# A change to a kernel

A Trainium2 kernel in raw Bass for eight cores. Each change is traced through the code before it is run; then its result is given, and at the end why.

## The inputs

From the reference program:

~~~python
D_MODEL = 1024
BATCH = 32
SEQ = 2048
DEPTH = 1
HEAD_DIM = 64
N_HEADS = D_MODEL // HEAD_DIM
N_HEADS_NA = N_HEADS // 2
N_HEADS_DIL = N_HEADS - N_HEADS_NA
GRID_W = 64
NA_ROWS_MAX = 8
NA_COLS = 16
DIL_PAIRS = ((128, 1), (512, 4), (2048, 16))
ROPE_THETA = 10000.0
N_GROUPS = 4
EXPERTS_PER_GROUP = 8
N_EXPERTS = N_GROUPS * EXPERTS_PER_GROUP
TOP_K_IN_GROUP = 2
D_EXPERT = 512
PLE_DIM = 256
EPS = 1e-6
NEG = -1e30
kernel_name = "hybrid_na_dilated_hiermoe_encoder"
def setup_inputs(seed: int = 0) -> dict:
    key = jax.random.key(seed)
    ks = jax.random.split(key, 23)
    f32 = jnp.float32
    D = D_MODEL
    na_w = N_HEADS_NA * HEAD_DIM
    dil_w = N_HEADS_DIL * HEAD_DIM
    def nrm(k, shape, sc):
        return sc * jax.random.normal(k, shape, f32)
    def gain(k, shape):
        return 1.0 + 0.05 * jax.random.normal(k, shape, f32)
    return {
        "x": nrm(ks[0], (BATCH, SEQ, D), 1.0),
        "p": nrm(ks[1], (DEPTH, BATCH, SEQ, PLE_DIM), 1.0),
        "g_attn": gain(ks[2], (DEPTH, D)),
        "w_qkv": nrm(ks[3], (DEPTH, D, 3 * D), D ** -0.5),
        "q_norm_na": gain(ks[4], (DEPTH, HEAD_DIM)),
        "k_norm_na": gain(ks[5], (DEPTH, HEAD_DIM)),
        "rpb_na": nrm(ks[6], (DEPTH, N_HEADS_NA, 2 * NA_ROWS_MAX - 1, 2 * NA_COLS - 1), 0.5),
        "q_norm_dil": gain(ks[7], (DEPTH, HEAD_DIM)),
        "k_norm_dil": gain(ks[8], (DEPTH, HEAD_DIM)),
        "g_out_na": gain(ks[9], (DEPTH, na_w)),
        "g_out_dil": gain(ks[10], (DEPTH, dil_w)),
        "w_o": nrm(ks[11], (DEPTH, D, D), D ** -0.5),
        "g_ffn": gain(ks[12], (DEPTH, D)),
        "w_router_group": nrm(ks[13], (DEPTH, D, N_GROUPS), D ** -0.5),
        "b_router_group": nrm(ks[14], (DEPTH, N_GROUPS), 0.01),
        "w_router_expert": nrm(ks[15], (DEPTH, N_GROUPS, D, EXPERTS_PER_GROUP), D ** -0.5),
        "b_router_expert": nrm(ks[16], (DEPTH, N_GROUPS, EXPERTS_PER_GROUP), 0.01),
        "w_exp_gate": nrm(ks[17], (DEPTH, N_EXPERTS, D, D_EXPERT), D ** -0.5),
        "w_exp_up": nrm(ks[18], (DEPTH, N_EXPERTS, D, D_EXPERT), D ** -0.5),
        "w_exp_down": nrm(ks[19], (DEPTH, N_EXPERTS, D_EXPERT, D), D_EXPERT ** -0.5),
        "g_ple": gain(ks[20], (DEPTH, D)),
        "w_ple_gate": nrm(ks[21], (DEPTH, D, D), D ** -0.5),
        "w_ple_proj": nrm(ks[22], (DEPTH, PLE_DIM, D), PLE_DIM ** -0.5),
    }
~~~

## The kernel

This version passes the check below. Parts that the changes do not touch are left out, as marked.

~~~python
# ... lines 1 to 5 stand in the diff
from concourse.bass_utils import run_bass_kernel_spmd
F32 = mybir.dt.float32
BF16 = mybir.dt.bfloat16
U8 = mybir.dt.uint8
I32 = mybir.dt.int32
ALU = mybir.AluOpType
AF = mybir.ActivationFunctionType
AX = mybir.AxisListType
S = 2048
D = 1024
NCH = 16
# ... lines 17 to 19 left out
class Buf:
    __slots__ = ("name", "last_w", "readers", "excl")
    def __init__(self, name="", excl=False):
        self.name = name
        self.last_w = None
        self.readers = []
        self.excl = excl
class Inst:
    __slots__ = ("eng", "fn", "deps", "is_dma", "dsem", "need_inc", "sem", "val", "odeps", "cost")
    def __init__(self, eng, fn, is_dma, dsem):
        self.eng = eng
        self.fn = fn
        self.deps = []
        self.is_dma = is_dma
        self.dsem = dsem
# ... lines 35 to 37 left out
        self.odeps = []
        self.cost = None
class DmaSem:
    def __init__(self, name, group=False, free=False):
        self.name = name
        self.free = free
# ... lines 44 to 49 stand in the diff
        self.nc = nc
        self.E = {"pe": nc.tensor, "act": nc.scalar, "dve": nc.vector, "pool": nc.gpsimd, "sp": nc.sync}
        self.insts = []
        self.dsems = []
# ... lines 54 to 56 left out
        self.bar_pending = set()
    def dma_sem(self, name, group=False, free=False):
        s = DmaSem(name, group, free)
        self.dsems.append(s)
        return s
    def barrier(self):
        carry = list(self.bar_deps) if self.bar_pending else []
        self.bar_deps = list(self.last.values()) + list(self.dmas_since) + carry
        self.bar_pending = set(self.ENGS)
        self.dmas_since = []
    def op(self, eng, fn, reads=(), writes=(), dsem=None, indep=False, extra=()):
        ins = Inst(eng, fn, dsem is not None, dsem)
        deps = {}
        xr = [b for b in reads if b.excl]
        if xr:
            writes = list(writes) + xr
        if indep:
            reads_d, writes_d = (), ()
        else:
            reads_d, writes_d = reads, writes
        for b in reads_d:
            if b.last_w is not None:
                deps[id(b.last_w)] = b.last_w
        for b in writes_d:
            if b.last_w is not None:
                deps[id(b.last_w)] = b.last_w
            for r in b.readers:
                deps[id(r)] = r
        if eng in self.bar_pending:
            self.bar_pending.discard(eng)
            for d in self.bar_deps:
                if d.is_dma or d.eng != eng:
                    deps[id(d)] = d
        for d in extra:
            deps[id(d)] = d
        for d in deps.values():
            if d is ins:
                continue
            ins.odeps.append(d)
            if d.eng == "pe" and eng == "pe" and not d.is_dma and dsem is None:
                continue
            ins.deps.append(d)
            d.need_inc = True
        for b in reads:
            b.readers.append(ins)
        for b in writes:
            b.last_w = ins
            b.readers = []
        self.insts.append(ins)
        if ins.is_dma:
            if not dsem.free:
                self.dmas_since.append(ins)
        else:
            self.last[eng] = ins
        return ins
    def reorder(self, i0):
        seg = self.insts[i0:]
        n = len(seg)
# ... lines 115 to 123 stand in the diff
                first[x.eng] = i
            if x.is_dma:
                if id(x.dsem) in lastd:
                    pre.add(lastd[id(x.dsem)])
                lastd[id(x.dsem)] = i
            for p in pre:
                succ[p].append(i)
            npred[i] = len(pre)
        base = {"pe": (0.25, 0.0), "act": (0.4, 0.0), "dve": (0.4, 0.0), "pool": (0.4, 0.0), "sp": (0.35, 0.0)}
        free = {k: 0.0 for k in self.ENGS}
        fut = {k: [] for k in self.ENGS}
        rdy = {k: [] for k in self.ENGS}
# ... lines 136 to 149 stand in the diff
                    s = fut[k][0][0]
                else:
                    continue
                if best is None or s < best[0]:
# ... lines 154 to 161 stand in the diff
                done = s + c + (x.cost or 4.0)
            else:
                c = x.cost or base[k][0]
                done = s + c
            free[k] = s + c
            out.append((s, i))
            for j in succ[i]:
                y = seg[j]
                r = done + (0.06 if y.eng == k and not x.is_dma else 0.22)
                if y.eng == k and not x.is_dma and k == "pe":
                    r = done
                if avail[j] < r:
# ... lines 174 to 180 stand in the diff
            if not x.is_dma:
                self.last[x.eng] = x
    def emit(self, stack, final_wait=()):
        nc = self.nc
        ecount = {k: 0 for k in self.E}
        eepoch = {k: 0 for k in self.E}
        for ins in self.insts:
            if ins.is_dma:
                ins.dsem.count += 16
                ins.sem = ins.dsem
                ins.val = ins.dsem.count
            elif ins.need_inc:
                if ecount[ins.eng] >= SEM_EPOCH:
                    ecount[ins.eng] = 0
                    eepoch[ins.eng] += 1
                ecount[ins.eng] += 1
                ins.sem = (ins.eng, eepoch[ins.eng])
# ... lines 198 to 207 left out
        for ins in self.insts:
            e = self.E[ins.eng]
            need = {}
            for d in ins.deps:
                key = d.sem
                val = d.sem.count if (d.is_dma and d.sem.group) else d.val
                if need.get(key, 0) < val:
                    need[key] = val
            w = waited[ins.eng]
# ... lines 217 to 224 left out
            if ins.is_dma:
                bi.then_inc(ins.dsem.handle, 16)
# ... lines 227 to 231 left out
class Arena:
# ... lines 233 to 235 left out
        self.top = 0
        self.peak = 0
    def alloc(self, shape, dtype):
        isz = 2 if dtype == BF16 else 4
        n = int(np.prod(shape))
        size = (n * isz + 63) // 64 * 64
        off = self.top
        self.last_off = off
        self.top += size
        self.peak = max(self.peak, self.top)
        assert self.top <= self.n, f"SBUF arena overflow {self.top} > {self.n}"
        ap = self.t[:, off:off + n * isz].bitcast(dtype)
        if len(shape) == 2:
            ap = ap.rearrange("p (a b) -> p a b", a=shape[0])
        elif len(shape) == 3:
            ap = ap.rearrange("p (a b c) -> p a b c", a=shape[0], b=shape[1])
        return ap
# ... lines 253 to 296 left out
    return np.stack(tiles, axis=1), tdelta, lists
# ... lines 298 to 309 left out
NT_NA = _NA_TILES.shape[1]
# ... lines 311 to 318 left out
NE_X = 32
# ... lines 320 to 322 left out
def build_program(nseq=4):
    nc = bass.Bass("TRN2", target_bir_lowering=False)
    def din(name, shape):
        return nc.dram_tensor(name, list(shape), F32, kind="ExternalInput").ap()
    x = din("x", [nseq, S, D])
    pin = din("p", [nseq, S, 256])
    g_attn = din("g_attn", [128, 8])
    w_qkv = din("w_qkv", [4, 128, 6144])
    c_vec = din("c_vec", [1, 2112])
    c_wr = din("c_wr", [128, 8 * 36])
    biasG = din("biasG", [8, 128, 7 * 128])
    w_o = din("w_o", [D, D])
    g_ffn = din("g_ffn", [1, D])
# ... lines 336 to 342 stand in the diff
    c_cos = din("c_cos", [S, 32])
    c_sin = din("c_sin", [S, 32])
    c_mx = din("c_mx", [128, 384])
    c_gout = din("c_gout", [128, 8])
    c_gd = din("c_gd", [1, 256])
# ... lines 348 to 353 stand in the diff
    NCK = NTOK // 128
    CAP = NTOK
    RPE = CAP // 128
# ... lines 357 to 365 stand in the diff
    dWo = nc.dram_tensor("dWo", [2, 128, 4096], BF16).ap()
    dEB = nc.dram_tensor("dEB", [8, 128, NT_NA * 128], BF16).ap()
    dRp = nc.dram_tensor("dRp", [NCH, 128, 256], F32).ap()
    dTbl = nc.dram_tensor("dTbl", [2 * 128, 4], I32).ap()
    P = Prog(nc)
    stack = contextlib.ExitStack()
    ARN = 212736
    ar = Arena(nc, stack, ARN)
    AR0 = nc.sbuf_base - ARN
    ps = [stack.enter_context(nc.psum_tensor(f"ps{i}", [128, 512], F32))[:, :] for i in range(8)]
    bPS = [Buf(f"ps{i}", excl=True) for i in range(8)]
    def op(eng, fn, r=(), w=(), dsem=None, indep=False, extra=(), cost=None):
        x = P.op(eng, fn, r, w, dsem, indep, extra)
        x.cost = cost
        return x
# ... lines 381 to 387 left out
    def act(o, i, func, r, w, **kw):
        c = 0.17 + 0.00085 * fe(i) + (0.2 if "accum_out" in kw else 0.0)
        op("act", lambda e: e.activation(out=o, in_=i, func=func, **kw), r, w, cost=c)
    def tt(eng, o, a, b, opx, r, w):
        n = fe(o)
        if eng == "pool":
            c = 0.45 + 0.15 * n
        elif a.dtype == F32 or o.dtype == F32:
            c = 0.14 + 0.00107 * n
        else:
            c = 0.11 + 0.00062 * n
        op(eng, lambda e: e.tensor_tensor(out=o, in0=a, in1=b, op=opx), r, w, cost=c)
    def ts(eng, o, a, s1, s2, op0, op1, r, w):
        c = 0.25 if eng == "pool" else 0.12 + 0.00062 * fe(o)
        if s2 is None:
            op(eng, lambda e: e.tensor_scalar(out=o, in0=a, scalar1=s1, scalar2=None, op0=op0), r, w, cost=c)
        else:
            op(eng, lambda e: e.tensor_scalar(out=o, in0=a, scalar1=s1, scalar2=s2, op0=op0, op1=op1), r, w, cost=c)
    def stt(o, a, sc, b, op0, op1, r, w):
        op("dve", lambda e: e.scalar_tensor_tensor(out=o, in0=a, scalar=sc, in1=b, op0=op0, op1=op1), r, w,
           cost=0.2 + 0.00107 * fe(o))
    def cp(eng, o, i, r, w):
        if eng == "act":
            op("act", lambda e: e.copy(out=o, in_=i), r, w, cost=0.17 + 0.00083 * fe(o))
        else:
            op(eng, lambda e: e.tensor_copy(out=o, in_=i), r, w, cost=0.14 + 0.00107 * fe(o))
    def red(o, i, opx, r, w):
        op("dve", lambda e: e.tensor_reduce(out=o, in_=i, axis=AX.X, op=opx), r, w, cost=0.14 + 0.00106 * fe(i))
    def recip(o, i, r, w):
        op("dve", lambda e: e.reciprocal(out=o, in_=i), r, w, cost=0.15 + 0.0068 * fe(o))
    def dma(eng, o, i, r, w, dsem, indep=False):
        return op(eng, lambda e: e.dma_start(out=o, in_=i), r, w, dsem, indep)
    def gather(o, src_ap, idx, r, w, dsem):
        op("pool", lambda e: e.indirect_dma_start(out=o, out_offset=None, in_=src_ap,
                                                  in_offset=bass.IndirectOffsetOnAxis(ap=idx, axis=0)), r, w, dsem)
    def scatter(dst_ap, i, idx, r, w, dsem):
        op("pool", lambda e: e.indirect_dma_start(out=dst_ap, out_offset=bass.IndirectOffsetOnAxis(ap=idx, axis=0),
                                                  in_=i, in_offset=None), r, w, dsem)
# ... lines 426 to 432 left out
    crow = ar.alloc([264], F32)
    tokw = ar.alloc([2, NCK, 2], I32)
    posE = ar.alloc([2, NCK], F32)
    posI = ar.alloc([2, NCK], I32)
# ... lines 437 to 459 left out
    htmp = [ar.alloc([D], F32) for _ in range(2)]
# ... lines 461 to 466 left out
    ar.top = setup_top
# ... lines 468 to 473 left out
    ar.top = mainA_top
    bC, bTri, bC2 = Buf("consts"), Buf("tri"), Buf("consts2")
    bWp, bWo = Buf("wp"), Buf("wo")
# ... lines 477 to 482 left out
    bEB = [Buf(), Buf()]
    bNf, bQb, bRp, bS8, bRb, bHt = ([Buf(), Buf()] for _ in range(6))
    bBt, bSqT, bHTf, bJ, bL, bRt = (Buf() for _ in range(6))
    bXT = [Buf() for _ in range(3)]
    bCol = [Buf() for _ in range(6)]
    bOT = [[[Buf() for _ in range(4)] for _ in range(4)] for _ in range(2)]
    bPos, bRun, bPosI = Buf("pos"), Buf("run"), Buf("posI")
    bPosS = [Buf() for _ in range(NCK // 4)]
# ... lines 491 to 498 left out
    bDEB = [Buf() for _ in range(8)]
    bDRp = Buf()
    CONST = [bC, bC2]
    sC = P.dma_sem("const", group=True)
    sSc = P.dma_sem("scat", group=True, free=True)
    sCast = P.dma_sem("wcast", group=True, free=True)
    sPz = P.dma_sem("permz")
    sWp = P.dma_sem("wple", group=True, free=True)
    sG3 = P.dma_sem("g3")
    sWp_ = P.dma_sem("wp")
    sWo_ = P.dma_sem("wo")
    sHl = [P.dma_sem(f"hl{i}") for i in range(3)]
    sHs = [P.dma_sem(f"hs{i}") for i in range(3)]
    sVs = [P.dma_sem(f"vs{i}") for i in range(2)]
    sV23 = [P.dma_sem(f"v23{i}") for i in range(2)]
    sEBl = [P.dma_sem(f"ebl{i}") for i in range(2)]
    sRp = [P.dma_sem(f"rp{i}") for i in range(2)]
    sXl_ = [P.dma_sem(f"xa{i}") for i in range(3)]
    sXs = [P.dma_sem(f"xs{i}") for i in range(3)]
    sDh = [P.dma_sem(f"dh{i}") for i in range(2)]
    sSet = [P.dma_sem(f"set{i}") for i in range(4)]
    finals = []
    dma("sp", ident_f, c_ident[:, :], [], [bC], sC, True)
    dma("sp", cidx, c_idx[:, 0:2], [], [bC], sC, True)
    dma("sp", crow, c_row[0:1, :].to_broadcast([128, 264]), [], [bC], sC, True)
    dma("sp", Wr, c_wr.rearrange("p (k j) -> p k j", j=36), [], [bC], sC, True)
    dma("sp", brow, c_vec[0:1, 2048:2084].to_broadcast([128, 36]), [], [bC], sC, True)
    dma("sp", gain_na, c_vec[0:1, 0:512].to_broadcast([128, 512]), [], [bC], sC, True)
    dma("sp", g_ffn_bc, g_ffn[0:1, :].to_broadcast([128, D]), [], [bC], sC, True)
    dma("pool", tri, c_tri[:, :], [], [bTri], P.dma_sem("tri"))
    dma("pool", Mx, c_mx[:, :], [], [bTri], P.dma_sem("mx"))
    op("pool", lambda e: e.memset(ones_b, 1.0), [], [bC2])
    op("pool", lambda e: e.memset(mhalf, -0.5), [], [bC2])
    op("pool", lambda e: e.memset(epsc, EPS), [], [bC2])
    cp("dve", ident_b, ident_f, [bC], [bC2])
    ts("dve", gain_na[:, 0:256], gain_na[:, 0:256], 0.125, None, ALU.mult, None, [bC], [bC2])
    ts("dve", run[:, 0, :], crow[:, 0:32], float(CAP), None, ALU.mult, None, [bC], [bRun])
# ... lines 536 to 547 left out
    def rsqrt(v, n, b, scale=1.0):
# ... lines 549 to 551 left out
    def setup_steps():
        st = []
        ar.top = setup_top
# ... lines 555 to 579 left out
        def rp():
# ... lines 581 to 590 left out
            dma("sp", dRp.rearrange("c p n -> p c n"), tb.rearrange("p c m t j -> p c (m t j)"), [bTb], [bDRp], sSet[3])
        def wo_(g):
            def go():
                for h in range(2):
                    w2 = wf[h][:, 0:4, :].rearrange("p k n -> p (k n)")[:, 0:2048].rearrange("p (k n) -> p k n", k=2)
                    dma("sp", w2, w_o[g * 512 + 256 * h:g * 512 + 256 * h + 256, :].rearrange("(k p) n -> p k n", p=128),
                        [], [bW1[h]], sSet[h])
                    o2 = wb.rearrange("p k n -> p (k n)")[:, 2048 * h:2048 * h + 2048].rearrange("p (k n) -> p k n", k=2)
                    for k in range(2):
                        ts("dve", o2[:, k, :], w2[:, k, :], got[:, 4 * g + 2 * h + k:4 * g + 2 * h + k + 1], None,
                           ALU.mult, None, [bW1[h]] + CONST, [bW2])
                dma("sp", dWo[g], wb.rearrange("p k n -> p (k n)")[:, 0:4096], [bW2], [bDWo[g]], sSet[2])
            return go
        def eb(h):
            def go():
                bt = htmp[0][:, 0:896].rearrange("p (t f) -> p t f", f=128)
                nm = XTn
                e_ = EB[h % 2]
                dma("sp", bt, biasG[h].rearrange("p (t f) -> p t f", f=128), [], [bHt[0]], sSet[0])
                act(bt, bt, AF.Exp, [bHt[0]], [bHt[0]])
                for t in range(NT_NA):
                    pos = 6 - t if t < 7 else t
                    tt("dve", e_[:, pos, :], bt[:, _NA_TDELTA[t], :], nm[:, t, :], ALU.mult, [bHt[0]] + CONST,
                       [bEB[h % 2]])
                dma("sp", dEB[h], e_.rearrange("p t f -> p (t f)"), [bEB[h % 2]], [bDEB[h]], sSet[3])
            return go
        ar.top = setup_top
        XTn = QKT[1].rearrange("p a t -> p (a t)")[:, 0:2 * NT_NA * 128].bitcast(F32).rearrange("p (t f) -> p t f", f=128)
        dma("sp", XTn, c_na.rearrange("p (t f) -> p t f", f=128), [], [bC], sC, True)
# ... lines 620 to 628 stand in the diff
            stmp["zero"] = P.insts[-1]
        wq(0)()
        dma("sp", Wp.rearrange("p k n -> p (k n)"), dWq[0], [bDWq[0]], [bWp], sWp_)
        st += [eb(h) for h in range(8)]
# ... lines 633 to 637 left out
    def load_wp(p):
        dma("sp", Wp.rearrange("p k n -> p (k n)"), dWq[p], [bDWq[p]], [bWp], sWp_)
    def load_wo(g):
        dma("sp", Wo.rearrange("p k n -> p (k n)"), dWo[g], [bDWo[g]], [bWo], sWo_)
    def qkv_steps(s, p, par):
# ... lines 643 to 682 left out
        def post2(c):
# ... lines 684 to 688 left out
            else:
                for t in range(2):
                    v = nf[i][:, 256 * t:256 * t + 256].rearrange("p (h u j) -> p h u j", h=4, u=2)
                    b = Bt[:, 256 * t:256 * t + 256].rearrange("p (h u j) -> p h u j", h=4, u=2)
                    for u in range(2):
                        sg = rope[i][:, 1, t, 32 * u:32 * u + 32].unsqueeze(1).to_broadcast([128, 4, 32])
# ... lines 695 to 735 left out
    def units(p, hl, half):
# ... lines 737 to 803 left out
        for g in groups:
            ms = []
            for it in g:
# ... lines 807 to 813 left out
                base = (1024 // it["st"]) * half
# ... lines 815 to 822 left out
    def attn_steps(s, p, par):
        group = p // 2
# ... lines 825 to 831 left out
        def mk_s(g, n, hl):
# ... lines 833 to 837 left out
            def go():
# ... lines 839 to 855 left out
                e_ = Eb[n % 3]
# ... lines 857 to 913 left out
        base = 0
# ... lines 915 to 952 left out
    def wo_steps(s, g, chunks):
# ... lines 954 to 956 left out
        def load(c):
            dma("sp", XT[c % 3], src[c], [bXM[s * NCH + c]] if g else [], [bXT[c % 3]], sXl_[c % 3])
# ... lines 959 to 1010 left out
        rd = [bL, bRt] + CONST
        wr = [bRt]
# ... lines 1013 to 1096 left out
        for _, i, j in sorted(prog):
            streams[i][0][j]()
    sTb = [P.dma_sem("pg0"), P.dma_sem("pg1"), P.dma_sem("tbw"), P.dma_sem("tbr")]
    sWb = [P.dma_sem(f"wb{i}") for i in range(6)]
    sWi = [P.dma_sem(f"wi{i}") for i in range(NWB)]
    sGa = [P.dma_sem(f"ga{i}") for i in range(4)]
    sY = [P.dma_sem(f"ys{i}") for i in range(3)]
    bTbl, bPermI = Buf("tbl"), Buf("permI")
    bYd = [Buf(f"yd{i}") for i in range(3)]
    WHY = "the table holds indices made by the routing arithmetic, which stay in range for all counts"
    def setup_phase():
        rt = Buf("setup")
        rd = [rt, bRun] + CONST
        wr = [rt]
        eid = crow[:, 0:32]
        cnt = ar.alloc([NE_X], F32)
        T = ar.alloc([NE_X], F32)
        big = ar.alloc([NE_X, RPE], F32)
# ... lines 1115 to 1119 left out
        E = [ar.alloc([NE_X], F32) for _ in range(2)]
        cp("dve", E[0], T, rd, wr)
        cur = 0
        for sh in (1, 2, 4, 8, 16):
# ... lines 1124 to 1128 left out
        Bv = E[1 - cur]
        tt("dve", Bv, Ec, T, ALU.subtract, rd, wr)
        cmp = ar.alloc([2, NE_X], F32)
        cmpm = ar.alloc([2, NE_X], F32)
        tmp = ar.alloc([2, NE_X], F32)
        jc = cidx[:, 0:2]
        jm = ar.alloc([2], F32)
        ts("dve", jm, jc, -1.0, None, ALU.add, None, rd, wr)
        Eb = Ec.unsqueeze(1).to_broadcast([128, 2, NE_X])
        tt("dve", cmp, jc.unsqueeze(2).to_broadcast([128, 2, NE_X]), Eb, ALU.is_ge, rd, wr)
        tt("dve", cmpm, jm.unsqueeze(2).to_broadcast([128, 2, NE_X]), Eb, ALU.is_ge, rd, wr)
        def lookup(o, c3, rowvec):
            tt("dve", tmp, c3, rowvec.unsqueeze(1).to_broadcast([128, 2, NE_X]), ALU.mult, rd, wr)
            red(o, tmp, ALU.add, rd, wr)
        ej, ejm, it, row, tf = (ar.alloc([2], F32) for _ in range(5))
        lookup(ej, cmp, crow[:, 96:128])
# ... lines 1145 to 1151 stand in the diff
        pg = [ar.alloc([128, 2], I32) for _ in range(2)]
        bpg = [Buf(), Buf()]
        dPr = dPerm.rearrange("(r c) o -> r (c o)", c=128)
        scat = [i for i in P.insts if i.dsem is sSc]
        for k in range(2):
            n = min(128, NT - 128 * k)
            if n > 0:
                op("pool", lambda e, k=k, n=n: e.indirect_dma_start(
                    out=pg[k][0:n, :, :].rearrange("p c o -> p (c o)"), out_offset=None, in_=dPr,
                    in_offset=bass.IndirectOffsetOnAxis(ap=rowI[0:n, k:k + 1], axis=0)),
                   rd, [bpg[k]], sTb[k], False, scat[-1:])
        tb = ar.alloc([2, 4], F32)
        tbi = ar.alloc([2, 4], I32)
        tt("dve", tb[:, :, 0], ej, ejm, ALU.not_equal, rd, wr)
        lookup(tf, cmp, crow[:, 160:192])
# ... lines 1167 to 1169 left out
        ts("dve", tb[:, :, 1], tf, float(NWB - 1), None, ALU.add, None, rd, wr)
        lookup(tf, cmp, crow[:, 192:224])
        ts("dve", tb[:, :, 2], tf, 2048.0 * (NWB - 1), None, ALU.add, None, rd, wr)
        lookup(tf, cmp, crow[:, 224:256])
        cp("dve", tb[:, :, 3], tf, rd, wr)
        cp("dve", tbi, tb, rd, wr)
        bT2 = Buf()
        dma("sp", dTbl.rearrange("(k p) f -> p k f", p=128), tbi, [rt], [bT2], sTb[2])
        dma("sp", tblI[0:1, :], dTbl.rearrange("(o j) f -> o (j f)", o=1), [bT2], [bTbl], sTb[3])
        for k in range(2):
            n = min(128, NT - 128 * k)
            if n <= 0:
                continue
            pf = ar.alloc([2, 128], F32)
            cp("dve", pf[0:n, 0, :], pg[k][0:n, :, 0], [bpg[k]], [rt])
# ... lines 1185 to 1216 stand in the diff
        return t[:, :].rearrange("p (a b) -> p a b", a=a)
    def expert_phase(W, bW0, mid):
        hG = [ar.alloc([D], BF16) for _ in range(4)]
        bHg = [Buf() for _ in range(4)]
        hGT = [own(f"hgt{i}", 8, 128) for i in range(2)]
        bHt = [Buf() for _ in range(2)]
# ... lines 1223 to 1228 left out
        Yt = [ar.alloc([D], F32) for _ in range(3)]
        bYt = [Buf() for _ in range(3)]
# ... lines 1231 to 1252 left out
        def free(e, names):
            for nm in names:
                e.free_register(bass.RegisterHandle(nm, e.engine))
        def wmm(o, lhsT, j, k, st, sp, r, w, extra=()):
# ... lines 1257 to 1272 left out
        def gu(j):
# ... lines 1274 to 1281 left out
            for k in range(8):
                wmm(ps[pu][:, :], h[:, k, :], j, 8 + k, k == 0, k == 7, [bHt[j % 2]], [bPS[pu]])
            act(sl[j % 2], ps[pg][:, :], AF.Silu, [bPS[pg]], [bSl[j % 2]])
            stt(av[j % 2], ps[pu][:, :], slotw[:, j:j + 1], sl[j % 2], ALU.mult, ALU.mult,
                [bPS[pu], bSl[j % 2], bPermI], [bAv[j % 2]])
        def ta(j):
            for k in range(4):
                tr(pA[:, k * 128:(k + 1) * 128], av[j % 2][:, k * 128:(k + 1) * 128], ident_b,
                   [bAv[j % 2]] + CONST, [bPS[1]])
            cp("act", aT[j % 2], pA[:, 0:512].rearrange("p (k t) -> p k t", k=4), [bPS[1]], [bAt[j % 2]])
        def dn(j):
            y = Yt[j % 3]
            for db in range(2):
                b = 6 + db
                for f in range(4):
# ... lines 1297 to 1303 stand in the diff
                def fn(e, m=m):
                    i0 = nc.next_id()
                    if m == 0:
                        st["v"] = [nc.values_load(tblI[0:1, 4 * j + i:4 * j + i + 1], engines=[e.engine], min_val=0,
# ... lines 1308 to 1311 left out
                    bi = e.dma_start(out=W[m][:, bass.ds(v[2], 2048)],
                                     in_=dW[m][bass.ds(v[1], 1), :, :].rearrange("o p f -> (o p) f"), cond=v[0])
                    st["t"].extend(temps("SP", i0, nc.next_id(), True))
                    if m == 5:
                        free(e, st["t"])
# ... lines 1317 to 1321 left out
        for j in range(NT + 2):
            if j + 3 < NT:
                g_(j + 3)
            if j < NT:
                gu(j)
            if j + 1 < NT:
                t_(j + 1)
            if 1 <= j <= NT:
                ta(j - 1)
            if j >= 2:
# ... lines 1332 to 1341 stand in the diff
        h3T = [ar.alloc([8, 128], BF16) for _ in range(2)]
        pTb = [ar.alloc([2, 128], BF16) for _ in range(2)]
        sg = [ar.alloc([512], F32) for _ in range(2)]
        ost = [ar.alloc([D], F32) for _ in range(3)]
        junk = ar.alloc([D], BF16)
        sq = [ar.alloc([1], F32) for _ in range(4)]
        bXl = [Buf() for _ in range(NX)]
        bPb = [Buf() for _ in range(3)]
        bOs = [Buf() for _ in range(3)]
        bH3, bH3T, bPTb, bSg = ([Buf(), Buf()] for _ in range(4))
# ... lines 1352 to 1358 stand in the diff
        pflat = pin.rearrange("s t f -> (s t) f")
# ... lines 1360 to 1381 stand in the diff
            for k in range(8):
                tr(pt[:, k * 128:(k + 1) * 128], h3[n][:, k * 128:(k + 1) * 128], ident_b, [bH3[n]] + CONST, [bPS[n]])
            cp("act", h3T[n], pt.rearrange("p (k t) -> p k t", k=8), [bPS[n]], [bH3T[n]])
            p2 = ps[2 + n][:, :].bitcast(BF16)
            for k in range(2):
                tr(p2[:, k * 128:(k + 1) * 128], pb[(c // 4) % 3][:, c % 4, k * 128:(k + 1) * 128], ident_b,
                   [bPb[(c // 4) % 3]] + CONST, [bPS[2 + n]])
            cp("act", pTb[n], p2[:, 0:256].rearrange("p (k t) -> p k t", k=2), [bPS[2 + n]], [bPTb[n]])
        def gate(c, db):
            n = c % 2
            pg, pp = 4 + db, 6 + db
            for k in range(2):
                mm(ps[pp][:, :], pTb[n][:, k, :], Wpp[:, k, db * 512:(db + 1) * 512], k == 0, k == 1,
                   [bPTb[n], bWp], [bPS[pp]])
            for k in range(8):
                mm(ps[pg][:, :], h3T[n][:, k, :], Wpg[:, k, db * 512:(db + 1) * 512], k == 0, k == 7,
                   [bH3T[n], bWp], [bPS[pg]])
# ... lines 1399 to 1405 stand in the diff
            dma("sp", oflat[128 * c:128 * c + 128, :], ost[c % 3], [bOs[c % 3]], [Buf()], sOo[c % 3])
# ... lines 1407 to 1420 stand in the diff
                hrow(c + 1)
                trans(c + 1)
            if ok(c):
                outp(c, 0)
                gate(c, 1)
            if ok(c + 2):
                stat(c + 2)
            if ok(c):
                outp(c, 1)
                store(c)
# ... lines 1431 to 1439 stand in the diff
    nslot = 4 * nseq
    for t in range(nslot):
        s, p = t // 4, t % 4
        streams = []
# ... lines 1444 to 1458 left out
        ncp = -(-6 * NE_X // (nslot - 1))
# ... lines 1460 to 1462 left out
    merge([(wo_steps(nseq - 1, 1, list(range(16))), 0.0, 1.0)])
    while ncast[0] < 6 * NE_X:
        cast_part()
    P.reorder(iA)
# ... lines 1467 to 1472 stand in the diff
    Wpg = ar.alloc([8, D], BF16)
    Wpp = ar.alloc([2, D], BF16)
    bWp = Buf("wple")
    bG3 = Buf("g3")
    mark_c = ar.top
    ar.alloc([NWB, 12288], BF16)
    W6 = [nc.alloc_sbuf_tensor_at(f"wx{m}", [128, NWB * 2048], BF16, offset=AR0 + ar.last_off + NWB * 4096 * m)
          for m in range(6)]
    bW0 = []
    for e in range(NWB):
# ... lines 1483 to 1498 stand in the diff
    return nc
def _host_inputs(inp, nseq_per_core, ncores):
    f32 = lambda a: np.ascontiguousarray(np.asarray(a, dtype=np.float32))
    cos, sin = _rope_tables()
    ri, ci = _na_bias_gather_index()
    rpb = np.asarray(inp["rpb_na"], dtype=np.float32)[0]
    biasg = rpb[:, ri, ci].reshape(8, 128, 7 * 128)
    cvec = np.zeros((1, 2112), np.float32)
    cvec[0, 0:256] = np.tile(f32(inp["q_norm_na"]).reshape(64), 4)
    cvec[0, 256:512] = np.tile(f32(inp["k_norm_na"]).reshape(64), 4)
    cvec[0, 512:768] = np.tile(f32(inp["q_norm_dil"]).reshape(64), 4)
    cvec[0, 768:1024] = np.tile(f32(inp["k_norm_dil"]).reshape(64), 4)
    cvec[0, 1024:1536] = f32(inp["g_out_na"]).reshape(512)
    cvec[0, 1536:2048] = f32(inp["g_out_dil"]).reshape(512)
    cvec[0, 2048:2052] = f32(inp["b_router_group"]).reshape(4)
    cvec[0, 2052:2084] = f32(inp["b_router_expert"]).reshape(32)
    wcat = np.concatenate([f32(inp["w_router_group"][0])] + [f32(inp["w_router_expert"][0][g]) for g in range(4)],
                          axis=1)
    wr = np.ascontiguousarray(wcat.reshape(8, 128, 36).transpose(1, 0, 2).reshape(128, 8 * 36))
    def pack(w, k):
        w = f32(w)
        n = w.shape[2]
        return np.ascontiguousarray(w.reshape(32, k, 128, n).transpose(0, 2, 1, 3).reshape(32, 128, k * n))
    cidx = np.zeros((128, 130), np.float32)
    cidx[:, 0] = np.arange(128)
# ... lines 1524 to 1529 stand in the diff
    def step(f):
        v = np.array([f(e) for e in range(32)], np.float32)
        d = np.zeros(32, np.float32)
        d[:31] = v[1:] - v[:-1]
        return d
    crow[0, 96:128] = step(lambda e: e)
    crow[0, 128:160] = step(lambda e: min(e + NWB - 1, 31))
    crow[0, 160:192] = step(lambda e: 1.0 if e <= 32 - NWB else 0.0)
    crow[0, 192:224] = step(lambda e: 2048 * ((e + NWB - 1) % NWB))
    crow[0, 224:256] = step(lambda e: 2048 * (e % NWB))
    crow[0, 256:264] = 8.0 - np.arange(8)
    w3 = f32(inp["w_qkv"][0]).reshape(8, 128, 3, 16, 64)
    wq = np.zeros((4, 128, 8, 768), np.float32)
    for q in range(4):
        h0 = 4 * q
        wq[q, :, :, 0:256] = w3[:, :, 0, h0:h0 + 4].transpose(1, 0, 2, 3).reshape(128, 8, 256)
        wq[q, :, :, 256:512] = w3[:, :, 1, h0:h0 + 4].transpose(1, 0, 2, 3).reshape(128, 8, 256)
        wq[q, :, :, 512:768] = w3[:, :, 2][:, :, [h0, h0 + 1, h0 + 2, h0 + 3]].transpose(1, 0, 2, 3).reshape(128, 8, 256)
    wq = wq.reshape(4, 128, 6144)
    gd = np.zeros((1, 256), np.float32)
    gd[0, 0:64] = f32(inp["q_norm_dil"]).reshape(64)
    gd[0, 64:128] = f32(inp["k_norm_dil"]).reshape(64)
    shared = {
        "g_attn": f32(inp["g_attn"]).reshape(8, 128).T.copy(),
        "w_qkv": wq,
        "c_vec": cvec,
        "c_wr": wr,
        "biasG": f32(biasg),
        "w_o": f32(inp["w_o"][0]),
        "g_ffn": f32(inp["g_ffn"]).reshape(1, D),
# ... lines 1560 to 1566 stand in the diff
        "c_cos": cos,
        "c_sin": sin,
        "c_mx": (np.abs(np.arange(384)[None, :] - 128 - np.arange(128)[:, None]) <= 64).astype(np.float32),
        "c_gout": np.concatenate([f32(inp["g_out_na"]).reshape(4, 128).T, f32(inp["g_out_dil"]).reshape(4, 128).T], axis=1).copy(),
        "c_gd": gd,
# ... lines 1572 to 1577 stand in the diff
    ps_ = f32(inp["p"][0])
    maps = []
    for i in range(ncores):
        m = dict(shared)
        m["x"] = xs[i * nseq_per_core:(i + 1) * nseq_per_core]
        m["p"] = ps_[i * nseq_per_core:(i + 1) * nseq_per_core]
        maps.append(m)
    return maps
def kernel(**inputs):
# ... lines 1587 to 1591 left out
    outs = [np.asarray(r["out"], dtype=np.float32) for r in res.results]
    return np.concatenate(outs, axis=0)
~~~

## The check

Each version is built for the chip and then run in the instruction-level simulator with its race detector on. The run must end, and the outputs must be finite and agree with the reference within bounds. A version can fail by a data race, a semaphore race, a deadlock, NaN or inf, wrong values, a read of memory that it has not written, or a refusal by the build. The simulator fills memory that was never written with NaN and refuses most reads of bytes that still belong to an earlier tile.

## Change 1, to the kernel above

~~~diff
--- before.py
+++ after.py
@@ -1,5 +1,4 @@
 import contextlib
-import heapq
 import numpy as np
 import concourse.bass as bass
 import concourse.mybir as mybir
@@ -44,6 +43,30 @@
         self.group = group
         self.count = 0
         self.handle = None
+def _push(h, x):
+    h.append(x)
+    i = len(h) - 1
+    while i and h[(i - 1) // 2] > x:
+        h[i] = h[(i - 1) // 2]
+        i = (i - 1) // 2
+    h[i] = x
+def _pop(h):
+    top, x = h[0], h.pop()
+    n = len(h)
+    if n:
+        i = 0
+        while True:
+            c = 2 * i + 1
+            if c >= n:
+                break
+            if c + 1 < n and h[c + 1] < h[c]:
+                c += 1
+            if h[c] >= x:
+                break
+            h[i] = h[c]
+            i = c
+        h[i] = x
+    return top
 class Prog:
     ENGS = ("pe", "act", "dve", "pool", "sp")
     def __init__(self, nc):
@@ -115,9 +138,15 @@
         pos = {id(x): i for i, x in enumerate(seg)}
         succ = [[] for _ in range(n)]
         npred = [0] * n
-        first, lastd = {}, {}
+        first, lastd, grp = {}, {}, {}
+        for i, x in enumerate(seg):
+            if x.is_dma and x.dsem.group:
+                grp.setdefault(id(x.dsem), set()).add(i)
         for i, x in enumerate(seg):
             pre = {pos[id(d)] for d in x.odeps if id(d) in pos}
+            for d in x.odeps:
+                if d.is_dma and d.dsem.group and not d.dsem.free:
+                    pre |= grp.get(id(d.dsem), set())
             if x.eng in first:
                 pre.add(first[x.eng])
             else:
@@ -136,14 +165,14 @@
         avail = [0.0] * n
         for i in range(n):
             if npred[i] == 0:
-                heapq.heappush(fut[seg[i].eng], (0.0, i))
+                _push(fut[seg[i].eng], (0.0, i))
         out = []
         while len(out) < n:
             best = None
             for k in self.ENGS:
                 t = free[k]
                 while fut[k] and fut[k][0][0] <= t:
-                    heapq.heappush(rdy[k], heapq.heappop(fut[k])[1])
+                    _push(rdy[k], _pop(fut[k])[1])
                 if rdy[k]:
                     s = t
                 elif fut[k]:
@@ -154,8 +183,8 @@
                     best = (s, k)
             s, k = best
             while fut[k] and fut[k][0][0] <= s:
-                heapq.heappush(rdy[k], heapq.heappop(fut[k])[1])
-            i = heapq.heappop(rdy[k])
+                _push(rdy[k], _pop(fut[k])[1])
+            i = _pop(rdy[k])
             x = seg[i]
             if x.is_dma:
                 c = 0.35 if k == "sp" else 1.0
@@ -174,7 +203,7 @@
                     avail[j] = r
                 npred[j] -= 1
                 if npred[j] == 0:
-                    heapq.heappush(fut[y.eng], (avail[j], j))
+                    _push(fut[y.eng], (avail[j], j))
         self.est = max(free.values())
         self.insts[i0:] = [seg[i] for _, i in out]
         for x in self.insts[i0:]:
@@ -336,7 +365,7 @@
     w_eg = din("w_eg", [32, 128, 4096])
     w_eu = din("w_eu", [32, 128, 4096])
     w_ed = din("w_ed", [32, 128, 4096])
-    g_ple = din("g_ple", [1, D])
+    g_ple = din("g_ple", [128, 8])
     w_pg = din("w_pg", [D, D])
     w_pp = din("w_pp", [256, D])
     c_ident = din("c_ident", [128, 128])
@@ -348,6 +377,7 @@
     c_na = din("c_na", [128, NT_NA * 128])
     c_tri = din("c_tri", [128, 128])
     c_idx = din("c_idx", [128, 130])
+    c_pz = din("c_pz", [128, 320])
     c_row = din("c_row", [1, 264])
     out = nc.dram_tensor("out", [nseq, S, D], F32, kind="ExternalOutput").ap()
     NTOK = nseq * S
@@ -357,9 +387,9 @@
     NT = 2 * NTOK // 128 + NE_X
     dXM = nc.dram_tensor("dXM", [NTOK, D], F32).ap()
     dH = nc.dram_tensor("dH", [NTOK, D], BF16).ap()
-    dPerm = nc.dram_tensor("dPerm", [NE_X * CAP, 2], I32).ap()
+    dPerm = nc.dram_tensor("dPerm", [NE_X * CAP + 4096, 2], I32).ap()
     dW = [nc.dram_tensor(f"dW{i}", [NE_X, 128, 2048], BF16).ap() for i in range(6)]
-    dY = nc.dram_tensor("dY", [NT * 128, D], F32).ap()
+    dY = nc.dram_tensor("dY", [2 * NTOK + NE_X * 256, D], F32).ap()
     dHT = nc.dram_tensor("dHT", [NCH, 128, D], BF16).ap()
     dV = nc.dram_tensor("dV", [NCH, 128, 384], BF16).ap()
     dWq = nc.dram_tensor("dWq", [4, 128, 6144], BF16).ap()
@@ -620,9 +650,16 @@
         zI = QKT[1].rearrange("p a t -> p (a t)")[:, 4096:6144].bitcast(I32)
         def zero():
             bz = Buf()
-            op("pool", lambda e: e.memset(zI, 0), [], [bz])
+            zc = htmp[1][:, 0:320]
+            dma("sp", zc, c_pz[:, :], [], [bHt[1]], sSet[0])
+            cp("dve", zI.rearrange("p (b n) -> p b n", n=256), zc[:, 0:256].unsqueeze(1).to_broadcast([128, 4, 256]),
+               [bHt[1]], [bz])
             nz = 2 * NE_X * CAP // 128
-            dPz = dPerm.rearrange("(p n) o -> p (n o)", p=128)
+            zJ = htmp[1][:, 512:576].bitcast(I32)
+            cp("dve", zJ, zc[:, 256:320], [bHt[1]], [bHt[1]])
+            dma("sp", dPerm[NE_X * CAP:NE_X * CAP + 4096, :].rearrange("(p n) o -> p (n o)", p=128), zJ, [bHt[1]],
+                [Buf()], sPz)
+            dPz = dPerm[0:NE_X * CAP, :].rearrange("(p n) o -> p (n o)", p=128)
             for z0 in range(0, nz, 1024):
                 zl = min(1024, nz - z0)
                 dma("sp", dPz[:, z0:z0 + zl], zI[:, 0:zl], [bz], [Buf()], sPz)
@@ -1145,7 +1182,7 @@
         lookup(ejm, cmpm, crow[:, 96:128])
         lookup(it, cmp, T)
         tt("dve", it, jc, it, ALU.subtract, rd, wr)
-        ts("dve", it, it, float(RPE - 1), None, ALU.min, None, rd, wr)
+        stt(it, cmp[:, :, 31], float(RPE), it, ALU.mult, ALU.add, rd, wr)
         stt(row, ej, float(RPE), it, ALU.mult, ALU.add, rd, wr)
         rowI = ar.alloc([2], I32)
         cp("dve", rowI, row, rd, wr)
@@ -1185,32 +1222,17 @@
             cp("dve", pf[0:n, 1, :], pg[k][0:n, :, 1].bitcast(F32), [bpg[k]], [rt])
             for m in range(2):
                 tr(ps[2 * k + m][:, 0:n], pf[0:n, m, :], ident_f[0:n, 0:n], [rt] + CONST, [bPS[2 * k + m]])
-            cp("dve", permI[:, 128 * k:128 * k + n], ps[2 * k][:, 0:n], [bPS[2 * k]], [bPermI])
+            tk = ps[2 * k][:, 0:n]
+            cp("dve", dstI[:, 128 * k:128 * k + n], tk, [bPS[2 * k]], [bPermI])
+            g1, g2 = pf[:, 0, :], pf[:, 1, :]
+            for z in (1, 2, 3):
+                src_ = tk if z == 1 else g1[:, 0:n]
+                ts("dve", g2[:, 0:n], tk, float(z * NTOK), -float(NTOK), ALU.is_ge, ALU.mult, [bPS[2 * k], rt], [rt])
+                tt("dve", g1[:, 0:n], src_, g2[:, 0:n], ALU.add, [bPS[2 * k], rt], [rt])
+            ts("dve", g1[:, 0:n], g1[:, 0:n], float(NTOK - 1), None, ALU.min, None, [rt], [rt])
+            cp("dve", permI[:, 128 * k:128 * k + n], g1[:, 0:n], [rt], [bPermI])
             cp("dve", slotw[:, 128 * k:128 * k + n], ps[2 * k + 1][:, 0:n], [bPS[2 * k + 1]], [bPermI])
         return Bv
-    def positions(Bv):
-        rt = Buf("positions")
-        rd = [rt, bRun, bPos, bPosI] + CONST
-        wr = [rt]
-        eid = crow[:, 0:32]
-        off = ar.alloc([NE_X], F32)
-        dof = ar.alloc([NE_X], F32)
-        base = ar.alloc([NE_X], F32)
-        ts("dve", base, eid, float(CAP), None, ALU.mult, None, rd, wr)
-        stt(off, Bv, 128.0, base, ALU.mult, ALU.subtract, rd, wr)
-        cp("dve", dof[:, 0:1], off[:, 0:1], rd, wr)
-        tt("dve", dof[:, 1:32], off[:, 1:32], off[:, 0:31], ALU.subtract, rd, wr)
-        big = ar.alloc([NCH, NE_X], F32)
-        sh = ar.alloc([NCH], F32)
-        for k in range(2):
-            for s0 in range(0, NCK, NCH):
-                pe_ = posE[:, k, s0:s0 + NCH]
-                tt("dve", big, pe_.unsqueeze(2).to_broadcast([128, NCH, NE_X]),
-                   base.unsqueeze(1).to_broadcast([128, NCH, NE_X]), ALU.is_ge, rd, wr)
-                tt("dve", big, big, dof.unsqueeze(1).to_broadcast([128, NCH, NE_X]), ALU.mult, rd, wr)
-                red(sh, big, ALU.add, rd, wr)
-                tt("dve", pe_, pe_, sh, ALU.add, rd, [bPos])
-        cp("dve", posI, posE, [bPos], [bPosI] + bPosS)
     def own(name, a, b):
         ar.alloc([a, b], BF16)
         t = nc.alloc_sbuf_tensor_at(name, [128, a * b], BF16, offset=AR0 + ar.last_off)
@@ -1297,7 +1319,7 @@
                     dlast[j] = wmm(ps[b][:, :], aT[j % 2][:, f, :], j, 16 + 2 * f + db, f == 0, f == 3,
                                    [bAt[j % 2]], [bPS[b]])
                 cp("dve", y[:, db * 512:(db + 1) * 512], ps[b][:, :], [bPS[b]], [bYt[j % 3]])
-            dma("sp", dY[128 * j:128 * j + 128, :], y, [bYt[j % 3]], [bYd[j % 3]], sY[j % 3])
+            scatter(dY[:, :], y, dstI[:, j:j + 1], [bYt[j % 3], bPermI], [bYd[j % 3]], sY[j % 3])
         def wload(j):
             st = {}
             for m in range(6):
@@ -1332,10 +1354,11 @@
                 dn(j - 2)
                 if j - 1 < NT:
                     wload(j - 1)
-            if j == 4:
-                mid()
+            mid(j)
     def final_phase(Wpg, Wpp, bWp):
-        NX = 8
+        NX, NY = 8, 6
+        YK = [[ar.alloc([D], F32) for _ in range(NY)] for k in range(2)]
+        bYk = [[Buf() for _ in range(NY)] for k in range(2)]
         XM = [ar.alloc([D], F32) for _ in range(NX)]
         pb = [ar.alloc([4, 256], BF16) for _ in range(3)]
         h3 = [ar.alloc([D], BF16) for _ in range(2)]
@@ -1352,7 +1375,7 @@
         bSq = [Buf() for _ in range(4)]
         bJ = Buf()
         sXl = [P.dma_sem(f"xl{i}") for i in range(NX)]
-        sY1 = [[P.dma_sem(f"ya{k}{i}") for i in range(NX)] for k in range(2)]
+        sY1 = [[P.dma_sem(f"ya{k}{i}") for i in range(NY)] for k in range(2)]
         sPb = [P.dma_sem(f"pb{i}") for i in range(3)]
         sOo = [P.dma_sem(f"oo{i}") for i in range(3)]
         finals.extend(sOo)
@@ -1360,22 +1383,22 @@
         oflat = out.rearrange("s t d -> (s t) d")
         def load(c):
             dma("sp", XM[c % NX], dXM[128 * c:128 * c + 128, :], [bXM[c]], [bXl[c % NX]], sXl[c % NX])
+            for k in range(2):
+                dma("sp", YK[k][c % NY], dY[k * NTOK + 128 * c:k * NTOK + 128 * c + 128, :], bYd, [bYk[k][c % NY]],
+                    sY1[k][c % NY])
         def loadp(g):
             dma("pool", pb[g % 3], pflat[512 * g:512 * g + 512, :].rearrange("(c p) f -> p c f", p=128),
                 [], [bPb[g % 3]], sPb[g % 3])
         def addy(c, k):
-            op("pool", lambda e: e.indirect_dma_start(
-                out=XM[c % NX], out_offset=None, in_=dY[:, :],
-                in_offset=bass.IndirectOffsetOnAxis(ap=posI[:, k, c:c + 1], axis=0), compute_op=ALU.add),
-               [bPosI] + bYd, [bXl[c % NX]], sY1[k][c % NX])
+            tt("dve", XM[c % NX], XM[c % NX], YK[k][c % NY], ALU.add,
+               [bXl[c % NX], bYk[k][c % NY]], [bXl[c % NX]])
         def stat(c):
             i = c % 4
             act(junk, XM[c % NX], AF.Square, [bXl[c % NX]], [bJ, bSq[i]], accum_out=sq[i])
             ts("pool", sq[i], sq[i], 1.0 / D, EPS, ALU.mult, ALU.add, [bSq[i]], [bSq[i]])
             tt("pool", sq[i], sq[i], mhalf[:, 0:1], ALU.pow, [bSq[i]] + CONST, [bSq[i]])
         def hrow(c):
-            stt(h3[c % 2], XM[c % NX], sq[c % 4], g_bc3, ALU.mult, ALU.mult,
-                [bXl[c % NX], bSq[c % 4], bG3], [bH3[c % 2]])
+            cp("act", h3[c % 2], XM[c % NX], [bXl[c % NX]], [bH3[c % 2]])
         def trans(c):
             n = c % 2
             pt = ps[n][:, :].bitcast(BF16)
@@ -1399,7 +1422,7 @@
         def outp(c, db):
             o = ost[c % 3]
             cs = slice(db * 512, (db + 1) * 512)
-            act(sg[db], ps[4 + db][:, :], AF.Sigmoid, [bPS[4 + db]], [bSg[db]])
+            act(sg[db], ps[4 + db][:, :], AF.Sigmoid, [bPS[4 + db], bSq[c % 4]], [bSg[db]], scale=sq[c % 4])
             tt("dve", sg[db], ps[6 + db][:, :], sg[db], ALU.mult, [bPS[6 + db], bSg[db]], [bSg[db]])
             tt("dve", o[:, cs], sg[db], XM[c % NX][:, cs], ALU.add, [bSg[db], bXl[c % NX]], [bOs[c % 3]])
         def store(c):
@@ -1407,14 +1430,14 @@
         for c in range(-7, NCK):
             def ok(v):
                 return 0 <= v < NCK
-            if ok(c + 7):
-                if (c + 7) % 4 == 0:
-                    loadp((c + 7) // 4)
-                load(c + 7)
-            if ok(c + 5):
-                addy(c + 5, 0)
-            if ok(c + 4):
-                addy(c + 4, 1)
+            if ok(c + 7) and (c + 7) % 4 == 0:
+                loadp((c + 7) // 4)
+            if ok(c + 6):
+                load(c + 6)
+            if ok(c + 3):
+                addy(c + 3, 0)
+            if ok(c + 2):
+                addy(c + 2, 1)
             if ok(c):
                 gate(c, 0)
             if ok(c + 1):
@@ -1431,9 +1454,11 @@
     tokF = XT[0][:, 0:NCK]
     dma("sp", tokF, c_idx[:, 2:2 + NCK], [], [bXT[0]], sXl_[0])
     cp("dve", tokw[:, 0, :, 0], tokF, [bXT[0]], [bC2])
-    cp("dve", tokw[:, 1, :, 0], tokF, [bXT[0]], [bC2])
+    ts("dve", tokw[:, 1, :, 0], tokF, float(NTOK), None, ALU.add, None, [bXT[0]], [bC2])
     setup = setup_steps()
+    iS = len(P.insts)
     merge([(qkv_steps(0, 0, 0), 0.0, 1.0), (setup, 0.0, 0.95)])
+    P.reorder(iS)
     P.barrier()
     iA = len(P.insts)
     load_wp(1)
@@ -1467,6 +1492,7 @@
     P.barrier()
     ar.top = persist_top
     permI = ar.alloc([256], I32)
+    dstI = ar.alloc([256], I32)
     slotw = ar.alloc([256], F32)
     tblI = ar.alloc([NT_MAX * 4], I32)
     g_bc3 = ar.alloc([D], F32)
@@ -1483,16 +1509,28 @@
         for m in range(6):
             bW0.append(op("sp", lambda en, e=e, m=m: en.dma_start(out=W6[m][:, 2048 * e:2048 * e + 2048], in_=dW[m][e]),
                           [bDW], [Buf()], sWi[e]))
-    Bv = setup_phase()
-    def mid():
-        positions(Bv)
-        dma("pool", Wpg, w_pg.rearrange("(k p) n -> p k n", p=128), [], [bWp], sWp, True)
-        dma("sp", g_bc3, g_ple[0:1, :].to_broadcast([128, D]), [], [bG3], sG3)
-        dma("pool", Wpp, w_pp.rearrange("(k p) n -> p k n", p=128), [], [bWp], sWp, True)
+    setup_phase()
+    gpl = ar.alloc([8], F32)
+    bGp = Buf("gpl")
+    dma("sp", gpl, g_ple[:, :], [], [bGp], sG3)
+    wpt = [g_bc3, ar.alloc([D], F32)]
+    bWt = [Buf(), Buf()]
+    sWt = [P.dma_sem("wt0"), P.dma_sem("wt1")]
+    def mid(j):
+        if j == 3:
+            dma("pool", Wpp, w_pp.rearrange("(k p) n -> p k n", p=128), [], [bWp], sWp, True)
+        k, r = (j - 4) // 4, (j - 4) % 4
+        if 0 <= k < 8 and r == 0:
+            dma("sp", wpt[k % 2], w_pg[128 * k:128 * k + 128, :], [], [bWt[k % 2]], sWt[k % 2])
+        k = (j - 11) // 4
+        if 0 <= k < 8 and (j - 11) % 4 == 0:
+            ts("dve", Wpg[:, k, :], wpt[k % 2], gpl[:, k:k + 1], None, ALU.mult, None, [bWt[k % 2], bGp], [bWp])
     expert_phase(W6, bW0, mid)
     P.barrier()
     ar.top = mark_c
+    iC = len(P.insts)
     final_phase(Wpg, Wpp, bWp)
+    P.reorder(iC)
     fw = finals
     P.emit(stack, final_wait=fw)
     build_program.info = dict(ninst=len(P.insts), nwait=P.nwait, nsem=P.nsem, sbuf_peak=ar.peak)
@@ -1524,6 +1562,11 @@
     cidx[:, 1] = np.arange(128) + 128
     cidx[:, 2:130] = np.arange(128)[None, :] * 128 + np.arange(128)[:, None]
     crow = np.zeros((1, 264), np.float32)
+    cpz = np.zeros((128, 128, 2), np.float32)
+    cpz[:, :, 0] = (2 * nseq_per_core * S + 128 * (np.arange(128) // 4))[:, None] + np.arange(128)[None, :]
+    cp2 = np.zeros((128, 32, 2), np.float32)
+    cp2[:, :, 0] = 2 * nseq_per_core * S + 4096 + np.arange(4096).reshape(128, 32)
+    cpz = np.concatenate([cpz.reshape(128, 256), cp2.reshape(128, 64)], axis=1)
     ev = np.arange(32)
     crow[0, 0:32] = ev
     crow[0, 32:96] = 128.0 * np.arange(64)
@@ -1560,7 +1603,7 @@
         "w_eg": pack(inp["w_exp_gate"][0], 8),
         "w_eu": pack(inp["w_exp_up"][0], 8),
         "w_ed": pack(inp["w_exp_down"][0], 4),
-        "g_ple": f32(inp["g_ple"]).reshape(1, D),
+        "g_ple": f32(inp["g_ple"]).reshape(8, 128).T.copy(),
         "w_pg": f32(inp["w_ple_gate"][0]),
         "w_pp": f32(inp["w_ple_proj"][0]),
         "c_ident": np.eye(128, dtype=np.float32),
@@ -1572,6 +1615,7 @@
         "c_tri": np.triu(np.ones((128, 128), np.float32), 1),
         "c_idx": cidx,
         "c_row": crow,
+        "c_pz": cpz,
         "c_na": np.ascontiguousarray(_NA_TILES.reshape(128, NT_NA * 128)),
     }
     xs = f32(inp["x"])
~~~

### Trace

1. Hunks in order.
- `heapq` is replaced by `_push`/`_pop`.
- `reorder` gains `grp` edges for group, non-free DMA semaphores.
- `g_ple` becomes [128,8]; `c_pz` [128,320] is new; `dPerm` gains 4096 rows; `dY` has 2·NTOK+8192 rows.
- `zero()` fills `dPerm` from `c_pz` via `htmp[1]`, `zI`, `zJ`, `sSet[0]`, `sPz`.
- `it` gets `+RPE·cmp[:,:,31]` in place of the clamp.
- `dstI` and `permI` come from `ps[2k]`; `positions` is removed.
- `dn` scatters into `dY` on `sY`; `mid(j)` runs every trip.
- `final_phase`: `YK` (12 tiles), DVE `addy`, `hrow` as a copy, sigmoid `scale=sq`, new lags.
- `tokw[:,1]` gains NTOK; `reorder(iS)` and `reorder(iC)` are added; `Wpg` is built from `wpt` and `gpl`.
- Host: `cpz`, `g_ple`.

2. Sizes. nseq=4 gives NTOK=CAP=8192, NCK=RPE=64, NT=160. `dY` has 24576 rows. `dPerm` has 266240 rows, or 2080 `dPr` rows. `_push` sifts up and `_pop` sifts the last element down, returning `top` also for a single element. The pop order equals that of `heapq`.

3. Can the `grp` edges form a cycle? Only `sC` is group and not free. The segment from `iS` starts after `setup = setup_steps()`, so the `XTn` load on `sC` lies before it. Whether a step closure issues further `sC` loads lies in lines left out. If one does, each consumer is placed after all `sC` loads, which is what the wait on `d.sem.count` needs. A cycle would require an `sC` load to be held behind a consumer of `bC`, and `indep=True` gives it no buffer dependence.

4. Does reordering let two DMAs on one semaphore swap? `lastd` chains them in program order, and `emit` counts after the reorder. Every `odeps` edge inside the segment is kept. The barrier is carried by the first instruction of each engine, and `pre.add(first[x.eng])` holds all others behind it. `self.last` is refreshed for the next `barrier()`.

5. `zero()` contents. nz = 2·32·8192/128 = 4096 words per partition, written as four DMAs of 1024. Partition p holds rows 2048p.., so its expert is p//4. The 256-word pattern gives row r the token 16384+128·e+(r mod 128) and weight 0. The fp32 to int32 copy turns 0.0 into bits 0, which is weight 0.0. The tail rows get 20480..24575, and the maximum is below 24576. `zJ` (words 512:576) does not overlap `zc` (0:320).

6. Can `sSet[0]` be met by a different increment? Other printed users are `eb` (into `htmp[0]`) and `wo_` (into `wf[0]`). The `zc` load writes `bHt[1]`, so no buffer ties it to the neighbouring `sSet[0]` loads. Both are issued from SP in chain order. The Trainium skill, DMA: Bandwidth & Descriptors, warns that with two DMAs in flight on one semaphore, the later one's increments can fill the earlier one's count. The question is whether SP holds any next `sSet[0]` load until the `zc` reader has passed its wait.
- After `zc`, SP has the `dPerm` stores, which wait on the DVE copies and hence on `zc`.
- In program order those stores would separate `zc` from any later `sSet[0]` load. With `reorder(iS)` they are not ready until about 4 µs after `zc`.
- A later `sSet[0]` load whose predecessors are done becomes available at `done + 0.22` of its `lastd` predecessor, in the model only. No semaphore wait is emitted for that edge, since `lastd` is not in `ins.deps`.

7. Following that. The `eb(h)` load writes `bHt[0]` and, in the printed lines, waits only on the readers of `eb(h−1)`. The `wo_` load with h=0 waits only on `bW1[0]`. The `rdy` heap prefers low indices. After `zc` completes in the model, the DVE copies must still run, behind other DVE work, before the stores become ready. A next `sSet[0]` load, if there is one after `zc`, would be ready at `done + 0.22` if its own buffer is free, so it could be issued on SP ahead of the stores. On the machine nothing would then stop it from overlapping `zc`. The same holds between `eb(7)` and the first `wo_`/`wq` load on `sSet[0]`, and between the `sSet[3]` stores of `eb(h)` and `eb(h+1)`, which use different `EB` buffers. In program order these were separated by intervening SP waits. The position of `zero` in `st` and the wait emission (lines 217 to 224) are left out. Any extra wait in `emit` for a shared semaphore cannot be seen, and the segment from `iA` was already reordered. The hazard is possible, not certain.

8. `sPz`. Five stores share it without group mode. `stmp["zero"]` is the last in the chain, with value 80, the full count. `dmas_since` puts all five into the barrier, and `need` takes the maximum per key, so only 80 is waited on. The next writer of `bHt[1]`, however, depends on the reader `zJ` store, value 16 on `sPz`. The four `zI` stores follow it on SP with `[Buf()]` writes and a wait only on the DVE copy `bz`.
- Five DMAs are in flight on `sPz`, and a wait `sPz >= 16` can be met by increments of stores two to five.
- Does a later writer of `bHt[1]` exist? `eb` uses only `bHt[0]`. `bHt` is a pair made with `bNf, bQb, bRp`, and `htmp` is two [D] buffers, which points to alternating use, but those users are in lines left out.
- The next write to `bHt[1]` after `zero`, even past the barrier, lists this store in `deps`. Past the barrier `waited` already holds 80 for that engine, so only a writer inside the merged segment emits the ambiguous wait. Before the change no `sPz` store read a tracked buffer that is written again.

9. Padding rows. For j ≥ total tiles, `cmp[31]`=1. The step table has d[31]=0, so ej=31 and it = j−total+64, giving row 2048+(j−total). Since total ≥128, j−total ≤ 31 and row ≤ 2079. Destinations there are unique. Padding in expert e's last tile goes to 16384+128e+r, also unique.

10. `permI`. Three compares against the original `tk` subtract NTOK each. 24575 becomes 8191, and 8200 becomes 8. For z=1 the `tt` has one PSUM input, which is legal. `g1`/`g2` overwrite `pf` under `rt`, after the transposes that read `rt`. Partitions ≥ n are written before they are read.

11. Scatter. Slot j%3 waits through `bYd` on the previous scatter of that slot, so each `sY` has one DMA in flight. All 16384 real rows are written before the barrier, and the final loads read only those.

12. `mid`. Load k is at j=4+4k and `ts` k at j=11+4k. Load k+2 is at 12+4k, after `ts` k, so the slot is reused in order. The first `ts` writes `bWp` after the `Wpp` load on `sWp`, which is now alone (count 16). `gpl` is loaded before use. `gpl[p,k]` = g[128k+p] matches the rows of `w_pg`.

13. Final phase. `load(c+6)` takes YK slot c%6, read at trips c−3 and c−2. XM slot (c−2)%8 was last read at trip c−2. `stat(c+2)` follows both adds. `sq[c%4]` is rewritten at trip c+2, after `outp(c)`. The matmul output has tokens on partitions, so sigmoid(rstd·(x·gW)) equals the reference. `YK` adds 48 KiB above `mark_c` in a region that held NWB·24 KiB of weights plus expert tiles. The total cannot be formed.

14. Weighing. Indices, ranges, operands and values close. Open are the shared non-group semaphores in the setup segment. The `zJ` store is now the first of five on `sPz` and a tracked reader of `bHt[1]`, so a next writer inside the merged segment would wait on 16 with five in flight (step 8). The `sSet` sharing under the new reorder is a second such place (step 7). Both come earliest in the run, and both depend partly on lines left out. The forecast is a semaphore race, with a pass as the next most likely result.

Verdict before the run: it fails with a semaphore race (chance of passing: 42 in 100).

### Result

The version failed with a semaphore race.

~~~text
SemaphoreRace: Activation (I-929) waits for semaphore $137 d_set0 >= 144, which can be met by SP (I-898) (incremented it to 144) and also by SP (I-926) (incremented it to 160): on hardware the wait may pass after either.
~~~

## Trying a fix

Steps 6 and 7 found it. Activation I-929, likely an `eb` exp, waits for `d_set0 >= 144`; SP I-898 supplies 144, and unordered I-926 supplies 160. The `lastd` edge must become a wait in `reorder`, which also covers step 8's `sPz` stores.

~~~diff
--- before.py
+++ after.py
@@ -155,4 +155,6 @@
                 if id(x.dsem) in lastd:
                     pre.add(lastd[id(x.dsem)])
+                    if not x.dsem.group:
+                        x.deps.append(seg[lastd[id(x.dsem)]])
                 lastd[id(x.dsem)] = i
             for p in pre:
~~~

Each reordered DMA on a non-group semaphore now waits for its predecessor's full count, so its increments come after all those that an earlier wait counted. The edge was already in `pre`, so neither the modelled schedule nor any count changes, and no cycle can arise. The pair across the start of a segment gets no new wait; SP's earlier waits likely cover it. An error in the later phases may still show. A pass is more likely than not. Chance of passing: 77 in 100.

The patched version passed the check.

The run confirms that a wait added to the bare `lastd` edge ends the report and that no second fault shows; the patched version was not run on a chip. It cures the fault but adds more order than needed: the waits reach all three reordered segments, and a DMA now waits for its predecessor even where no wait counts that predecessor alone, as among the four `zI` stores on `sPz`. A pair across the start of a segment rests, as the forecast says, on a guess.

## Why change 1 failed

Before the change, SP's program order protected these lines: the `dEB[h]` store waits on the DVE multiplies, which follow the Exp, and it stood before the next `sSet[0]` load. `P.reorder(iS)` can move a load into another buffer ahead of that store.

The rule comes from the Trainium skill, "DMA: Bandwidth & Descriptors": increments of a later DMA can fill an earlier DMA's count. A chip would be harmed, since Exp could read partitions of `bt` that have not landed. It is enough that the later DMA is ordered after the increments that the wait counted.

The trace in hindsight. Step 14 led with a cause the run did not report, the `sPz` wait; the real one came second. Steps 6 and 7 decided it: `lastd` emits no wait, so `sSet[0]` loads into different buffers overlap. They centred on `zc`, whose reader is DVE; the waiter was Activation, so the load whose count was awaited is likelier one of `eb`, with a load into another buffer as the later one.

Step 7, "these were separated by intervening SP waits", is not shown for the `sSet[3]` stores by the `EB` buffers: the waits on those buffers before store h+1 reach, through DVE, store h−1, not store h. The version before the change passed, so the printed lines do not show the step to be false.

Steps 8 and 14 rested on a left-out writer of `bHt[1]`. No run reported a race on `sPz`, but the patched version puts waits between those stores, so its pass does not show whether they were one. Steps 3 and 7 also rested on left-out lines. The message settles that no wait which `emit` added held I-926 back until the reader of I-898 had passed.

To carry over. When a list scheduler is applied to a segment that ran in program order, list every non-group DMA semaphore in it that serves more than one DMA. Wherever some instruction waits for the count of one of these DMAs, check that emitted waits, not a bare ordering edge, hold the next DMA on that semaphore until the counted one has completed or that instruction has passed its wait.
